# A change to a kernel

A Trainium2 kernel in raw Bass. Each change is traced through the code before it is run; then its result is given, and at the end why.

## The inputs

From the reference program:

~~~python
D_MODEL = 1024
BATCH = 1
SEQ = 256
DEPTH = 1
N_META = 16
BLOCK = 128
D_FF = 2816
EPS = 1e-6
NEG_INF = -1e30
MLA_HEADS = 8
MLA_Q_RANK = 256
MLA_KV_RANK = 128
MLA_NOPE_DIM = 64
MLA_ROPE_DIM = 32
MLA_QK_DIM = MLA_NOPE_DIM + MLA_ROPE_DIM
MLA_V_DIM = 64
ROPE_THETA = 10000.0
FOX_HEADS = 8
FOX_HEAD_DIM = 64
D_MIX = MLA_HEADS * MLA_V_DIM + FOX_HEADS * FOX_HEAD_DIM
IN_SPLITS = (MLA_Q_RANK, MLA_KV_RANK, MLA_ROPE_DIM, 3 * FOX_HEADS * FOX_HEAD_DIM, FOX_HEADS)
D_IN = sum(IN_SPLITS)
HG_HEADS = 8
HG_DK = 128
HG_DV = D_MODEL // HG_HEADS
HG_KW = HG_HEADS * HG_DK
HG_VW = HG_HEADS * HG_DV
HG_CHUNK = 32
CONV_WIDTH = D_MODEL
CONV_K = 31
IN_SIZES = (HG_KW, HG_KW, HG_VW, HG_VW, CONV_WIDTH, CONV_WIDTH, D_MODEL, D_MODEL)
IN_SPLITS_2 = tuple(int(s) for s in np.cumsum(IN_SIZES)[:-1])
N_IN = sum(IN_SIZES)
PEER_HEADS = 8
PEER_NKEYS = 128
PEER_EXPERTS = PEER_NKEYS * PEER_NKEYS
PEER_DQ = 256
PEER_TOPK = 16
PEER_BLOCK = 128
_drawn_inputs = setup_inputs
def setup_inputs(seed=0):
    out = dict(first_inputs(seed))
    for name, value in second_inputs(seed + 1).items():
        if name != "x":
            out[name + "_2"] = value
    return out
def setup_inputs(seed=0):
    import zlib
    import numpy as np
    out = dict(_drawn_inputs(seed))
    spreads = {}
    factors = {'g_ffn1': 5.328,
     'g_mix': 5.182,
     'g_cq': 8.0,
     'g_ckv': 8.0,
     'g_q_mla': 8.0,
     'g_k_mla': 8.0,
     'g_q_fox': 8.0,
     'g_k_fox': 8.0,
     'g_ffn2': 6.301,
     'ada_b_2': 3.912,
     'norm1_g_2': 8.0,
     'hg_norm_g_2': 45.881,
     'conv_b_2': 64.0,
     'conv_ln_g_2': 64.0,
     'conv_ln_b_2': 64.0,
     'norm2_g_2': 59.456,
     'final_g_2': 7.932}
    for name, (base, spread) in spreads.items():
        noise = np.random.default_rng([zlib.crc32(name.encode()), seed]).standard_normal(out[name].shape)
        drawn = base * np.exp(spread * noise) if base else spread * noise
        out[name] = jnp.asarray(drawn.astype(out[name].dtype))
    for name, factor in factors.items():
        out[name] = (out[name] * factor).astype(out[name].dtype)
    return out
~~~

## The kernel

This version passes the check below. Parts that the changes do not touch are left out, as marked.

~~~python
from contextlib import ExitStack
import numpy as np
import concourse.bass as bass
from concourse import mybir
F32 = mybir.dt.float32
F32R = mybir.dt.float32r
U32 = mybir.dt.uint32
ACT = mybir.ActivationFunctionType
ALU = mybir.AluOpType
AX_X = mybir.AxisListType.X
P = 128
D = 1024
KT = D // P
SEQ = 256
N_META = 16
T = N_META + SEQ
X0 = N_META
TT = SEQ // P
D_FF = 2816
FT = D_FF // P
EPS = 1e-6
HEADS = 8
QK = 96
NOPE = 64
ROPE = 32
HD = 64
# ... lines 27 to 32 left out
RING = 4
# ... lines 34 to 36 left out
ADA_Q = 4
# ... lines 38 to 61 left out
BASE = {}
_at = 0
for _name, _n in PARTS:
    BASE[_name] = _at
# ... lines 66 to 75 left out
N_COLS = _at
# ... lines 77 to 88 left out
        at = CON[name][0]
# ... lines 90 to 106 left out
    for at in (NOPE, NOPE + half):
# ... lines 108 to 123 left out
def runs(base, n, peel=0):
    at, out = base, []
# ... lines 126 to 134 left out
def each_piece(eng, base, n, body, peel=0):
    for at, turns in runs(base, n, peel):
# ... lines 137 to 142 left out
def program(nc, a, out):
    ctx = ExitStack()
    with ctx:
        def sb(name, shape, dt=F32):
            return ctx.enter_context(nc.sbuf_tensor(name, shape, dt))
        def sem(name):
            return ctx.enter_context(nc.semaphore(name))
        pairs = nc.dram_tensor("pairs", (NKEYS * NKEYS, 2 * D), F32, kind="Internal").ap()
        ps = ctx.enter_context(nc.psum_tensor("ps", [P, 8, 512], F32))
# ... lines 152 to 155 left out
        cols = sb("cols", [P, N_COLS])
        con = sb("con", [P, N_CONSTS])
        masks = sb("masks", [P, (len(LEVELS) - 1) * P], U32)
        rstd = sb("rstd", [P, T])
# ... lines 160 to 164 left out
        eps = sb("eps", [P, 1])
        warm = sb("warm", [P, 1])[:, :]
# ... lines 167 to 170 left out
        def place(at=None):
            if at is not None:
                spot[0] = at
        def view(*shape):
            n = int(np.prod(shape))
            assert spot[0] + n <= ARENA, (spot[0], n)
            v = arena[:, spot[0]:spot[0] + n]
            spot[0] += n
            names = "abcd"[:len(shape)]
            if len(shape) == 1:
                return v
            return v.rearrange(f"p ({' '.join(names)}) -> p {' '.join(names)}",
                               **dict(zip(names, shape)))
# ... lines 184 to 187 left out
        def C(name):
            at, n = CON[name]
            return con[:, at:at + n]
        def V(name, k=0, n=1):
            return cols[:, COL[name] + k:COL[name] + k + n]
# ... lines 193 to 198 left out
        split = spot[0]
        w_hi, w_hi_f = parts("w_hi", 4, HALF)
        w_lo, _ = parts("w_lo", 4, HALF)
        u_hi, u_hi_f = parts("u_hi", KT, T)
        u_lo, _ = parts("u_lo", KT, T)
        parts_end = spot[0]
        glu_lo, _ = parts("glu_lo", FT, T)
        act_g = view(RING, T)
        act_end = spot[0]
        place(phase)
        sq = view(KT, T)
        praw = view(12, T)
        assert spot[0] <= split, "the second feed-forward's first weights are split while the heads' outputs are used"
        lat_sq = act_g
# ... lines 213 to 218 left out
        ckvn = view(T)
        cumz = view(T)
# ... lines 221 to 226 stand in the diff
        fk = view(HEADS // 2, T)
        vM = view(3, HEADS * HD)
        vF = view(3, HEADS * HD)
# ... lines 230 to 310 left out
        part_u = sb("part_u", [P, 2, TT, TOPK], U32)
        eidx = sb("eidx", [P, HEADS * TT * TOPK], U32)
# ... lines 313 to 318 stand in the diff
        small_in = sem("small_in")
        final_in = sem("final_in")
# ... lines 321 to 324 left out
        set_up = sem("set_up")
# ... lines 326 to 328 left out
        sq_done = sem("sq_done")
        ss_done = sem("ss_done")
        sqrt_done = sem("sqrt_done")
        rstd_done = sem("rstd_done")
        u_scaled = sem("u_scaled")
        u_done = sem("u_done")
        hi_done = sem("hi_done")
        lo_done = sem("lo_done")
        half_used = sem("half_used")
        u_hi_done = sem("u_hi_done")
        u_lo_done = sem("u_lo_done")
        glu_made = sem("glu_made")
        glu_high = sem("glu_high")
        keys_in = sem("keys_in")
        silu_done = sem("silu_done")
        glu_done = sem("glu_done")
        down_done = sem("down_done")
        h_done = sem("h_done")
        proj_ev = sem("proj_ev")
        fv_ev = sem("fv_ev")
        lat_mm = sem("lat_mm")
        lat_sqrt = sem("lat_sqrt")
# ... lines 351 to 442 left out
        gain_mm = sem("gain_mm")
        out_done = sem("out_done")
# ... lines 445 to 451 stand in the diff
        GATES = [ACT.Silu, ACT.Sigmoid, ACT.Sigmoid]
# ... lines 453 to 455 left out
        LEVEL_BANKS = [2, 0]
# ... lines 457 to 459 left out
        def half_number(part, piece, e):
            return (piece - GAPS[part]) * 2 + e
# ... lines 462 to 465 left out
        NORM_COLS = [slice(0, T), slice(0, T), xc, xc, xc]
# ... lines 467 to 486 left out
        def _(sp):
            sp.dma_start(h[:, :, :], a["x_t"]).then_inc(x_in, 16)
            def load(piece, slot):
                sp.wait_ge(used, piece - (RING - 1))
                src = a["stream"][piece] if isinstance(piece, int) else \
                    a["stream"][bass.ds(piece, 1)].rearrange("o p m -> p (o m)")
                sp.dma_start(ring[:, slot, :], src).then_inc(landed[slot], 16)
            def load_ada(kt, q):
                sp.wait_ge(ada_step, kt * ADA_Q + (q + 3))
                n = kt * ADA_Q + q
                src = a["ada"][n] if isinstance(n, int) else a["ada"][bass.ds(n, 1)].rearrange("o p w -> p (o w)")
                sp.dma_start(ada_ring[:, q % 2, :], src).then_inc(ada_in[q % 2], 16)
            def pair_up(block):
                first = block * P if isinstance(block, int) else bass.ds(block * P, P)
# ... lines 501 to 516 left out
            first = RING + KT // 2 * 2 * RING
# ... lines 518 to 545 left out
        def _(pool):
            pool.memset(eps[:, :], EPS).then_inc(set_up, 1)
            for q in range(ADA_Q):
                pool.memset(ada_acc[:, q, :], 0.0).then_inc(ada_step, 1)
            def low(k, piece, slot, e):
                half = slot % 2 * 2 + e
                pool.wait_ge(hi_done, half_number(k, piece, e + 1))
                if e:
                    pool.wait_ge(lo_done, piece + (1 - GAPS[k]))
                    if isinstance(piece, int) and piece in (BASE["ffn2"], BASE["w_b"]):
                        pool.wait_ge(used, piece)
                _, lo, hi = w_parts(k)
                pool.tensor_tensor(lo[:, half, :], ring[:, slot, e * HALF:(e + 1) * HALF], hi[:, half, :], ALU.subtract
                                   ).then_inc(used if e else lo_done, 1)
# ... lines 560 to 564 left out
            pool.wait_ge(h_done, 3 * KT)
# ... lines 566 to 573 left out
            for n in range(ROWS):
# ... lines 575 to 581 left out
                elif SLOT_AT[n] >= ARENA_SLOTS:
                    pool.wait_ge(q_mm, q_pieces(RING_HEADS[SLOT_AT[n] - ARENA_SLOTS]))
                pool.indirect_dma_start(slot_of(n), None, pairs, bass.IndirectOffsetOnAxis(ap=eidx[:, n:n + 1], axis=0)
# ... lines 585 to 592 stand in the diff
                    act.wait_ge(landed[slot], turn * 16 + 16)
                if not isinstance(n, int) or n >= 4:
                    act.wait_ge(half_used, n - 3)
                half = slot % 2 * 2 + e
                act.activation(w_parts(k)[0][:, half, :], ring[:, slot, e * HALF:(e + 1) * HALF], ACT.Copy).then_inc(hi_done, 1)
            def high2(k, piece, slot, turn):
                for e in range(2):
                    high(k, piece + 2, (slot + 2) % RING, turn + (slot + 2) // RING, e)
# ... lines 601 to 621 stand in the diff
                act.wait_ge(ss_done, n + 1)
                act.activation(rstd[:, 0:w], ps[:, 0, 0:w], ACT.Sqrt, bias=eps[:, :]).then_inc(sqrt_done, 1)
            def ffn(k):
# ... lines 625 to 633 stand in the diff
                t = n % TT
                act.wait_ge(pT_mm, n + 1)
# ... lines 636 to 639 left out
                act.activation(probsT[:, n % 2, 0:full, :],
                               ps[:, bank, 0:full * P].rearrange("p (a b) -> p a b", b=P), ACT.Copy)
                act.activation(probsT[0:N_META, n % 2, full, :], ps[0:N_META, bank, full * P:full * P + P], ACT.Copy
                               ).then_inc(pT_ev, 1)
            def head_out(n):
                hd, t = divmod(n, TT)
                half = HD * (hd % 2)
# ... lines 647 to 683 stand in the diff
                           ).then_inc(fstat_sqrt, 1)
            for b in range(4):
                act.wait_ge(q_raw_mm, b + 1)
                src = ps[0:QK, HEAD_BANKS[b], :].rearrange("p (a t) -> p a t", a=2)
                act.activation(qm[0:QK, 2 * b:2 * b + 2, :], src, ACT.Copy, scale=V("g_q")[0:QK])
                act.activation(qsq[0:QK, 2 * b:2 * b + 2, :], src, ACT.Square).then_inc(q_raw_ev, 1)
            for hd in range(HEADS):
                act.wait_ge(k_raw_mm, hd + 1)
                src = ps[0:NOPE, HEAD_BANKS[hd % 4], 0:T]
                act.activation(km[0:NOPE, hd, :], src, ACT.Copy, scale=V("g_k")[0:NOPE])
                act.activation(ksq[0:NOPE, hd, :], src, ACT.Square).then_inc(k_raw_ev, 1)
            act.wait_ge(mstat_mm, 1)
            act.activation(mrms[:, 0:32], ps[:, 6, 0:32], ACT.Sqrt, bias=eps[:, :]).then_inc(mstat_sqrt, 1)
# ... lines 697 to 699 left out
            for t in range(3):
                n = P if t < 2 else N_META
                act.activation(vM[0:n, t, :], ps[0:n, t, :], ACT.Copy).then_inc(vm_ev, 1)
            fr = slice(FL_ROW, FL_ROW + HEADS)
            act.wait_ge(z_done, 3)
            act.activation(logf[fr, 1, :], logf[fr, 1, :], ACT.Exp, scale=-1.0).then_inc(f_exp, 1)
            act.wait_ge(f_exp, 1)
            act.activation(logf[fr, 2, :], logf[fr, 1, :], ACT.Ln, bias=1.0).then_inc(f_ln, 1)
            units = 2 * HEADS * TT
            for n in range(units):
# ... lines 710 to 714 left out
                act.activation(probs[:, n % 4, 0:keys_n], ps[:, n % 3, 0:keys_n], ACT.Exp,
                               bias=nmx[:, n:n + 1], scale=q_scale(hd, t),
# ... lines 717 to 721 left out
            probs_out(units - 2)
            head_out(units - 3)
# ... lines 724 to 734 stand in the diff
            for r in (1, 2):
                act.activation(lb[:, r], lb[:, r], ACT.Exp).then_inc(lb_e, 1)
            act.dma_start(keys, a["keys"]).then_inc(keys_in, 16)
            u_high(3)
            def z_copy(to, fn, piece, slot, turn):
                for e in range(2):
                    act.wait_ge(half_used, half_number(1, piece, e + 1))
# ... lines 742 to 768 left out
            act.activation(key, pre, ACT.Identity, scale=-1.0, bias=1.0).then_inc(f_done, 1)
            act.wait_ge(half_used, half_number(1, BASE["z_gate"] - 1, 2))
# ... lines 771 to 778 left out
            act.activation(sq2[:, :, :], z[:, 0], ACT.Square).then_inc(ln_act, 1)
# ... lines 780 to 782 left out
            act.activation(rstd[:, 0:SEQ], ps[:, LN_BANK, 0:SEQ], ACT.Sqrt, bias=eps[:, :]).then_inc(ln_act, 1)
# ... lines 784 to 790 left out
            act.activation(cv_hi[:, :, :], z[:, 0], ACT.Copy).then_inc(cv_hi_done, 1)
# ... lines 792 to 799 left out
            for b in range(4):
                act.wait_ge(oh_mm, b + 1)
                flat = slice(2 * b, 2 * b + 2)
                act.activation(o_h[:, flat, :].rearrange("p h t -> p (h t)"), ps[:, b, :], ACT.Copy).then_inc(oh_ev, 1)
                act.activation(sq2[:, flat, :].rearrange("p h t -> p (h t)"), ps[:, b, :], ACT.Square).then_inc(oh_ev, 1)
# ... lines 805 to 807 left out
            act.activation(o_rms, ps[:, 0, 0:2 * HEADS], ACT.Sqrt, bias=eps[:, :]).then_inc(on_act, 1)
# ... lines 809 to 815 left out
            for m in range(KT):
                late(12 + m)
                act.wait_ge(merged, m + 1)
                act.activation(m_hi[:, m, :], gates[:, 1, m, :], ACT.Copy).then_inc(m_hi_done, 1)
            norm(4, before=[lambda n=n: late(n) for n in range(20, 24)])
            def tok_copy(n):
                act.wait_ge(tok_mm, n + 1)
                act.activation(hf[:, n // 2, n % 2 * 512:n % 2 * 512 + 512], ps[:, 6 + n % 2, :], ACT.Copy).then_inc(tok_ev, 1)
# ... lines 824 to 826 left out
            def first_head(t):
                c = slice(t * P, (t + 1) * P)
                for e in range(2):
                    act.wait_ge(q_mm, t * 2 + e + 1)
                    act.activation(qh[:, 0, e, c], ps[:, e, c], ACT.Copy).then_inc(q_ev, 1)
# ... lines 832 to 836 left out
            def half_head(hd, e):
# ... lines 838 to 840 left out
                act.activation(qh[:, hd % 2, e, :], ps[:, q_bank(hd) + e, 0:SEQ], ACT.Copy).then_inc(q_ev, 1)
# ... lines 842 to 853 left out
            def mean_root(t):
                act.wait_ge(fin_step, FINAL_STEPS * t + 3)
                act.activation(fin[:, 2 * t + 1:2 * t + 2], fin[:, 2 * t:2 * t + 1], ACT.Sqrt, bias=eps[:, :],
                               scale=1.0 / D).then_inc(fin_act, 1)
            for g, group in enumerate(GROUPS):
# ... lines 859 to 863 left out
                for n in range(group.start, group.stop):
# ... lines 865 to 867 left out
                    act.activation(diag[:, n % DIAGS, :], ident, ACT.Copy, scale=wts[:, w:w + 1]).then_inc(diag_made, 1)
# ... lines 869 to 874 left out
                if g == GAIN_AFTER + 1:
                    act.wait_ge(gain_mm, 1)
                    for half in range(2):
                        act.activation(y_gain[:, half * 512:half * 512 + 512], ps[:, 6 + half, :], ACT.Copy).then_inc(tok_ev, 1)
# ... lines 879 to 882 left out
        def _(dve):
            steps = {}
            def then(ins, s):
                steps[s.name] = steps.get(s.name, 0) + 1
                ins.then_inc(s, 1)
                dve.wait_ge(s, steps[s.name])
            dve.wait_ge(cols_in, 16)
# ... lines 890 to 896 stand in the diff
                    dve.wait_ge(u_hi_done, KT * n + k + 1)
                    dve.tensor_tensor(u_lo[:, k, 0:w], u[:, k, 0:w], u_hi_f[:, k, 0:w], ALU.subtract).then_inc(u_lo_done, 1)
                def shifted(k):
                    dve.wait_ge(u_scaled, KT * (n - 3) + k + 1)
                    dve.tensor_scalar(u[:, k, 0:w], u[:, k, 0:w], shift(k), None, ALU.add).then_inc(u_done, 1)
                dve.wait_ge(sqrt_done, n + 1)
                dve.reciprocal(rstd[:, 0:w], rstd[:, 0:w]).then_inc(rstd_done, 1)
# ... lines 904 to 923 stand in the diff
                dve.wait_ge(hi_done, half_number(k, piece, 1))
                dve.tensor_tensor(w_lo[:, half, :], ring[:, slot, 0:HALF], w_hi_f[:, half, :], ALU.subtract).then_inc(lo_done, 1)
            def low2(k, piece, slot):
                low(k, piece + 2, (slot + 2) % RING)
            def ada_add(kt, q):
                dve.wait_ge(ada_in[q % 2], kt * 32 + (q // 2 * 16 + 16))
                dve.wait_ge(ada_step, kt * ADA_Q + (q + 1))
                dve.scalar_tensor_tensor(ada_acc[:, q, :], ada_ring[:, q % 2, :], silu_c[:, bass.ds(kt, 1)],
                                         ada_acc[:, q, :], ALU.mult, ALU.add).then_inc(ada_step, 1)
            def ffn(k):
                base = BASE["ffn2" if k else "ffn1"]
                w = SEQ if k else T
# ... lines 936 to 951 stand in the diff
                        low2(k, piece, piece % RING)
                else:
                    n = FT // (2 * RING)
# ... lines 955 to 959 left out
                    for piece in range(n * 2 * RING, FFN_P):
                        if piece < FT:
                            body(piece, piece % RING)
                        elif piece < FFN_P - 1:
                            low2(k, piece, piece % RING)
                        if piece % 2 and piece < KT * ADA_Q:
                            ada_add(piece // (2 * RING), piece % (2 * RING) // 2)
                c = slice(0, T) if k == 0 else xc
                for m in range(KT):
# ... lines 969 to 983 stand in the diff
            for k in range(2):
                dve.scalar_tensor_tensor(cqn[:, k, :], praw[:, k, xc], V("g_cq", k), lat_rms[:, 0, xc], ALU.mult, ALU.mult
                                         ).then_inc(lat_done, 1)
            dve.scalar_tensor_tensor(ckvn, praw[:, 2, :], V("g_ckv"), lat_rms[:, 1, :], ALU.mult, ALU.mult
# ... lines 988 to 997 left out
            dve.wait_ge(half_used, half_number(0, BASE["w_out"], 0))
            dve.tensor_scalar(km[pr, :, :], pe_all, V("g_k")[pr], None, ALU.mult).then_inc(kpe_done, 1)
# ... lines 1000 to 1002 left out
            dve.reciprocal(frms[0:N_META, 32:40], frms[0:N_META, 32:40]).then_inc(frec, 1)
# ... lines 1004 to 1044 left out
            then(dve.tensor_tensor_scan(cumz[fr, :], C("ones")[fr, 0:1].broadcast_to([HEADS, T]), logf[fr, 3, :], 0.0,
                                        ALU.mult, ALU.add), cum_done)
# ... lines 1047 to 1055 left out
            def scale_p(n):
# ... lines 1057 to 1059 left out
                dve.reciprocal(rinv[:, n:n + 1], rsum[:, n:n + 1]).then_inc(rinv_done, 1)
# ... lines 1061 to 1065 left out
            for n in range(units):
# ... lines 1067 to 1069 left out
                if n % 2 and n >= units // 2:
                    ada_add(KT // 2 + n // 8, n // 2 % ADA_Q)
# ... lines 1072 to 1080 stand in the diff
            ffn(1)
            norm(3, lambda k: gain1[:, k:k + 1], lambda k: ada[:, k:k + 1])
            dve.wait_ge(ada_mm, 2)
            then(dve.tensor_tensor(ada[:, 24:48], ps[:, 1, 24:48], V("ada_b", 24, 24), ALU.add), ada_done)
            then(dve.scalar_tensor_tensor(gain2[:, :], ada[:, 32:40], 1.0, V("norm2", 0, KT), ALU.add, ALU.mult), ada_done)
# ... lines 1086 to 1112 left out
            def z_low(n):
# ... lines 1114 to 1116 left out
                dve.wait_ge(hi_done, half_number(1, piece, e + 1))
# ... lines 1118 to 1151 left out
            def level_out(n):
# ... lines 1153 to 1155 left out
                src = ps[:, LEVEL_BANKS[n % 2]:LEVEL_BANKS[n % 2] + 2, :].rearrange("p k t -> p (k t)")
# ... lines 1157 to 1388 left out
        def _(pe):
# ... lines 1390 to 1394 left out
            def split_tile(dst, k, piece, slot, e, w, ready=None, x=(u_hi, u_lo)):
                half = slot % 2 * 2 + e
                hi, lo, _ = w_parts(k)
                parts_ready(k, piece, e)
                for b in range(KT):
                    if ready:
                        ready(b)
                    block = slice(b * P, (b + 1) * P)
                    pe.matmul(dst, hi[:, half, block], x[0][:, b, 0:w], start=(b == 0), stop=False)
                    pe.matmul(dst, hi[:, half, block], x[1][:, b, 0:w], start=False, stop=False)
                    mm = pe.matmul(dst, lo[:, half, block], x[0][:, b, 0:w], start=False, stop=(b == KT - 1))
                mm.then_inc(half_used, 1)
            def blk(slot, b):
                return ring[:, slot, b * P:(b + 1) * P]
            LAG = 3
            def square_mean(n, k):
# ... lines 1411 to 1417 stand in the diff
                for k in range(first, KT):
                    square_mean(n, k)
            def ffn(k):
                base = BASE["ffn2" if k else "ffn1"]
                w = SEQ if k else T
                def up(piece, slot, turn):
                    f = piece - (base - FT * k)
                    if not (k == 0 and isinstance(piece, int) and piece < RING):
                        pe.wait_ge(glu_done, f - (RING - 1))
# ... lines 1427 to 1435 stand in the diff
                    f = (piece - (base + FT)) * 2
                    for e in range(2):
                        half = slot % 2 * 2 + e
                        parts_ready(k, piece, e)
                        first = isinstance(f, int) and f + e == 0
# ... lines 1441 to 1447 left out
                        mm.then_inc(half_used, 1)
# ... lines 1449 to 1452 left out
                for m in range(KT):
                    block = slice(m * P, (m + 1) * P)
                    for e in range(2):
                        half = last % 2 * 2 + e
                        hi, lo = glu_hi[:, FT - 2 + e, 0:w], glu_lo[:, FT - 2 + e, 0:w]
                        pe.matmul(ps[:, m, 0:w], w_hi[:, half, block], hi, start=False, stop=False)
# ... lines 1459 to 1465 stand in the diff
                pe.sem_inc(half_used, 1)
            def ada_sums(first, end):
                pe.wait_ge(ada_step, KT * ADA_Q + ADA_Q)
                flat = ada_acc.rearrange("p q w -> p (q w)")
# ... lines 1470 to 1491 stand in the diff
            pe.wait_ge(proj_ev, 9)
            for p in range(2):
                piece = BASE["w_in"] + 6 + p
                for e in range(2):
                    half = piece % 2 * 2 + e
                    parts_ready(0, piece, e)
                    for b in range(2):
                        k = p * 4 + e * 2 + b
                        wide = slice(b * 512, (b + 1) * 512)
                        for t, (at, n) in enumerate(token_tiles(0, 3)):
                            pe.matmul(ps[0:n, t, :], u_hi[:, k, at:at + n], w_hi[:, half, wide], start=(k == 0), stop=False)
                            pe.matmul(ps[0:n, t, :], u_lo[:, k, at:at + n], w_hi[:, half, wide], start=False, stop=False)
# ... lines 1504 to 1509 stand in the diff
                for s, (at, n) in enumerate(tiles):
                    for j in range(4):
                        col = 16 * kind + s * 8 + j * 2
                        mm = pe.matmul(ps[0:n, 6, col:col + 2], sq[:, 4 * kind + j, at:at + n], two, start=True, stop=True)
# ... lines 1514 to 1519 stand in the diff
                    for k in range(2):
# ... lines 1521 to 1534 left out
            def fox_key(j):
                if j:
                    pe.wait_ge(fox_done, (4, 8, 9)[j - 1])
                spread(ps[:, FK_BANKS[j], :], frms, 1, j, token_tiles(0, 3)).then_inc(fk_mm, 1)
# ... lines 1539 to 1546 left out
            pe.wait_ge(fv_ev, 3)
# ... lines 1548 to 1595 left out
            def scores_of(n):
# ... lines 1597 to 1611 left out
                pe.matmul(ps[:, n % 3, keys_n - P:keys_n], ident, C("neg_mask"), start=False, stop=True).then_inc(s_mm, 1)
            def turn_probs(n):
# ... lines 1614 to 1621 left out
                pe.transpose(ps[0:N_META, bank, full * P:(full + 1) * P],
                             probs[:, n % 4, full * P:full * P + N_META], ident).then_inc(pT_mm, 1)
# ... lines 1624 to 1646 left out
            for p in range(4):
# ... lines 1648 to 1650 left out
                for e in range(2):
                    m = 2 * p + e
                    for b in range(KT):
                        mm = pe.matmul(ps[:, m, 0:SEQ], blk(slot, e * KT + b), oT[:, b, 0:SEQ], start=(b == 0), stop=(b == KT - 1))
# ... lines 1655 to 1662 stand in the diff
            def z_piece(piece, slot, turn):
                m = (piece - BASE["z"]) * 2
                for e in range(2):
                    if not isinstance(m, int) or m + e >= 4:
                        pe.wait_ge(z_ev, m + e - 3)
                    first = isinstance(m, int) and m + e == 0
                    split_tile(ps[:, Z_BANKS[slot % 2 * 2 + e], 0:SEQ], 1, piece, slot, e, SEQ,
                               (lambda b: pe.wait_ge(u_lo_done, 3 * KT + b + 1)) if first else None)
            each_piece(pe, BASE["z"], 16, z_piece, peel=2)
            pe.wait_ge(ada_done, 4)
            for p in range(4):
                piece = BASE["zi"] + p
                slot = piece % RING
                for e in range(2):
# ... lines 1677 to 1687 left out
                    mm.then_inc(half_used, 1)
# ... lines 1689 to 1765 left out
            def last_product(name, first, x, ready=None):
                for m in range(KT):
# ... lines 1768 to 1770 left out
                    elif first < 2 * KT or m < 4:
                        pe.wait_ge(dense_ev, first + m - 3)
                    else:
                        pe.wait_ge(h_done, 3 * KT + m - 3)
# ... lines 1775 to 1815 left out
            def first_head(t):
                slot = BASE["wq"] % RING
                c = slice(t * P, (t + 1) * P)
                if t == 0:
                    pe.wait_ge(landed[slot], BASE["wq"] // RING * 16 + 16)
# ... lines 1821 to 1827 stand in the diff
                    pe.wait_ge(q_mm, q_pieces(0))
                    pe.sem_inc(used, 1)
# ... lines 1830 to 1902 left out
def layout(x):
# ... lines 1904 to 1908 left out
    w_in = f["w_in"][0]
# ... lines 1910 to 1922 left out
    cols = np.zeros((P, N_COLS), np.float32)
# ... lines 1924 to 1962 left out
~~~

## The check

Each version is built for the chip and then run in the instruction-level simulator with its race detector on. The run must end, and the outputs must be finite and agree with the reference within bounds. A version can fail by a data race, a semaphore race, a deadlock, NaN or inf, wrong values, a read of memory that it has not written, or a refusal by the build. The simulator fills memory that was never written with NaN and refuses most reads of bytes that still belong to an earlier tile. The race detector takes semaphore waits and drains, with what follows from them, as order. Queue order serves between TensorE's matmuls and transposes, except in the row-tile case below; on another engine it does not order a compute instruction's write after an earlier compute instruction's read, whatever the distance. It also counts as data races, when nothing orders them, two engines on one PSUM bank and 32-partition quadrant, reads included; two matmuls from different row tiles of one tiling mode into one bank and quadrant; and two Pool instructions in which different Q7 cores both read or both write the same 16 partitions, the cores being counted from each operand's start partition. A wait on an engine's compute instruction covers its earlier compute instructions. Most reads of SBUF or PSUM bytes last written under another tensor's name are refused, padding included.

## Change 1, to the kernel above

~~~diff
--- before.py
+++ after.py
@@ -221,6 +221,7 @@
         ncumz = view(T)
         logf = view(4, T)
         pe_sq = view(T)
+        rtok = view(3)
         assert spot[0] <= act_end - RING * T
         place(split)
         fqz = view(HEADS, SEQ)
@@ -313,6 +314,9 @@
         landed = [sem(f"weights_landed{i}") for i in range(RING)]
         used = sem("weights_used")
         x_in = sem("x_in")
+        gate_scaled = sem("gate_scaled")
+        proj_sq = sem("proj_sq")
+        rt_ev = sem("rt_ev")
         cols_in = sem("cols_in")
         con_in = sem("con_in")
         mask_in = sem("mask_in")
@@ -445,7 +449,10 @@
         assert N_PIECES % RING == 2
         block = ctx.enter_context(nc.Block())
         xc = slice(X0, T)
-        PROJ_BANKS = 6
+        PROJ_BANKS = [1, 2, 3, 4, 5, 0, 1, 2, 0, 3, 4, 5]
+        PROJ_HELD = [0, 0, 0, 0, 0, 0, 1, 2, 6, 3, 4, 5]
+        STAT_BANKS = [7, 0, 0, 0, 0]
+        RAW_GAINS = ["g_ffn1", "g_mix", "g_ffn2"]
         HEAD_BANKS = [3, 4, 5, 7]
         FK_BANKS = [2, 0, 1, 2]
         NORM_BANKS = [0, 1, 2, 6]
@@ -585,8 +592,8 @@
                                         ).then_inc(landing(n)[0], 16)
         @block.scalar
         def _(act):
+            act.dma_start(cols[:, :], a["cols"]).then_inc(cols_in, 16)
             act.dma_start(con[:, :], a["con"]).then_inc(con_in, 16)
-            act.dma_start(cols[:, :], a["cols"]).then_inc(cols_in, 16)
             def high(k, piece, slot, turn, e):
                 n = half_number(k, piece, e)
                 if e == 0:
@@ -601,21 +608,30 @@
             def u_high(n):
                 w = NORM_COLS[n].stop - NORM_COLS[n].start
                 for k in range(KT):
-                    act.wait_ge(u_done, KT * n + k + 1)
+                    act.wait_ge(u_done, KT * (n - 3) + k + 1)
                     act.activation(u_hi[:, k, 0:w], u[:, k, 0:w], ACT.Copy).then_inc(u_hi_done, 1)
+            def raw_high(n, k):
+                c = NORM_COLS[n]
+                if n:
+                    act.wait_ge(h_done, KT * (n - 1) + k + 1)
+                act.activation(u_hi[:, k, 0:c.stop - c.start], h[:, k, c], ACT.Copy, scale=V(RAW_GAINS[n], k)
+                               ).then_inc(u_hi_done, 1)
+            def raw_square(n, k):
+                c = NORM_COLS[n]
+                act.activation(sq[:, k, 0:c.stop - c.start], h[:, k, c], ACT.Square).then_inc(sq_done, 1)
+            def raw_root(n):
+                w = NORM_COLS[n].stop - NORM_COLS[n].start
+                act.wait_ge(ss_done, n + 1)
+                act.activation(rstd[:, 0:w], ps[:, STAT_BANKS[n], 0:w], ACT.Sqrt, bias=eps[:, :]).then_inc(sqrt_done, 1)
             def norm(n, between=(), before=()):
                 c = NORM_COLS[n]
                 w = c.stop - c.start
-                if n == 0:
-                    act.wait_ge(x_in, 16)
-                    act.wait_ge(set_up, 1)
                 dst = sq if n < 3 else sq2
                 act.activation(warm, eps[:, :], ACT.Sqrt)
                 for k in range(KT):
                     if k < len(before):
                         before[k]()
-                    if n:
-                        act.wait_ge(h_done, KT * (n - 1) + k + 1)
+                    act.wait_ge(h_done, KT * (n - 1) + k + 1)
                     act.activation(dst[:, k, 0:w], h[:, k, c], ACT.Square).then_inc(sq_done, 1)
                 for part in between:
                     part()
@@ -625,9 +641,11 @@
                 base = BASE["ffn2" if k else "ffn1"]
                 w = SEQ if k else T
                 def body(piece, slot, turn):
-                    act.wait_ge(half_used, half_number(k, piece, 1))
-                    act.activation(act_g[:, slot, 0:w], ps[:, 2 * slot, 0:w], ACT.Silu).then_inc(silu_done, 1)
-                    high2(k, piece, slot, turn)
+                    ahead = piece + 2, (slot + 2) % RING, turn + (slot + 2) // RING
+                    high(k, *ahead, 0)
+                    act.wait_ge(gate_scaled, piece - (base - FT * k) + 1)
+                    act.activation(act_g[:, slot, 0:w], act_g[:, slot, 0:w], ACT.Silu).then_inc(silu_done, 1)
+                    high(k, *ahead, 1)
                 each_piece(act, base, FT, body, peel=0 if k else RING)
                 each_piece(act, base + FT, FFN_P - FT - 1, lambda *piece: high2(k, *piece))
             def probs_out(n):
@@ -647,37 +665,55 @@
                 act.wait_ge(o_mm, n + 1)
                 act.activation(oT[half:half + HD, hd // 2, t * P:(t + 1) * P],
                                ps[half:half + HD, 5 + n % 2, 0:P], ACT.Copy).then_inc(o_ev, 1)
-            norm(0, [lambda: high(0, 0, 0, 0, 0), lambda: high(0, 0, 0, 0, 1)])
-            u_high(0)
+            act.wait_ge(set_up, 1)
+            act.activation(warm, eps[:, :], ACT.Sqrt)
+            act.wait_ge(cols_in, 16)
+            act.wait_ge(x_in, 16)
+            for k in range(KT // 2):
+                raw_high(0, k)
+            high(0, 0, 0, 0, 0)
+            for k in range(KT // 2, KT):
+                raw_high(0, k)
+            high(0, 0, 0, 0, 1)
+            for k in range(KT):
+                raw_square(0, k)
             for e in range(2):
                 high(0, 1, 1, 0, e)
-            act.wait_ge(cols_in, 16)
+            raw_root(0)
             act.activation(silu_c[:, :], V("c", 0, KT), ACT.Silu).then_inc(silu_c_done, 1)
             ffn(0)
-            norm(1, [lambda: high2(0, BASE["w_in"] - 1, (BASE["w_in"] - 1) % RING, (BASE["w_in"] - 1) // RING)])
+            act.activation(warm, eps[:, :], ACT.Sqrt)
+            for k in range(KT):
+                raw_high(1, k)
+                raw_square(1, k)
+            high2(0, BASE["w_in"] - 1, (BASE["w_in"] - 1) % RING, (BASE["w_in"] - 1) // RING)
+            raw_root(1)
             act.dma_start(wuq[:, :, :], a["wuq"]).then_inc(small_in, 16)
             act.dma_start(wuk, a["wuk"]).then_inc(small_in, 16)
             act.dma_start(wuv, a["wuv"]).then_inc(small_in, 16)
             act.dma_start(masks[:, :], a["masks"]).then_inc(mask_in, 16)
-            u_high(1)
+            def proj_square(i):
+                if i != 3:
+                    act.wait_ge(proj_ev, i + 1)
+                    act.activation(lat_sq[:, i, :] if i < 3 else sq[:, i - 4, :], praw[:, i, :], ACT.Square).then_inc(proj_sq, 1)
             for i in range(12):
                 piece = BASE["w_in"] + i // 2
-                act.wait_ge(half_used, half_number(0, piece, i % 2 + 1))
-                src = ps[:, i % PROJ_BANKS, 0:T]
-                copy = act.activation(praw[:, i, :], src, ACT.Copy)
-                if i == 3:
-                    copy.then_inc(proj_ev, 1)
-                else:
-                    act.activation(lat_sq[:, i, :] if i < 3 else sq[:, i - 4, :], src, ACT.Square).then_inc(proj_ev, 1)
                 high(0, piece + 2, (piece + 2) % RING, (piece + 2) // RING, i % 2)
+                if i >= 2:
+                    proj_square(i - 2)
                 if i == 8:
                     act.wait_ge(lat_mm, 1)
                     act.activation(lat_rms[:, 0, :], ps[:, 6, 0:T], ACT.Sqrt, bias=eps[:, :]).then_inc(lat_sqrt, 1)
                     act.activation(lat_rms[:, 1, :], ps[:, 7, 0:T], ACT.Sqrt, bias=eps[:, :]).then_inc(lat_sqrt, 1)
+            for i in (10, 11):
+                proj_square(i)
+            act.activation(rtok[:, 0:2], ps[:, 7, T:T + 2], ACT.Copy).then_inc(rt_ev, 1)
+            act.activation(rtok[0:N_META, 2:3], ps[0:N_META, 7, T + 2:T + 3], ACT.Copy).then_inc(rt_ev, 1)
+            act.wait_ge(rt_ev, 2)
             act.wait_ge(half_used, half_number(0, BASE["w_out"], 0))
             for t in range(3):
                 n = P if t < 2 else N_META
-                act.activation(vF[0:n, t, :], ps[0:n, t, :], ACT.Copy).then_inc(fv_ev, 1)
+                act.activation(vF[0:n, t, :], ps[0:n, t, :], ACT.Copy, scale=rtok[0:n, t:t + 1]).then_inc(fv_ev, 1)
             act.wait_ge(fstat_mm, 1)
             act.activation(frms[:, 0:32], ps[:, 6, 0:32], ACT.Sqrt, bias=eps[:, :]).then_inc(fstat_sqrt, 1)
             act.activation(frms[0:N_META, 32:40], ps[0:N_META, 6, 32:40], ACT.Sqrt, bias=eps[0:N_META, :]
@@ -724,11 +760,15 @@
             probs_out(units - 1)
             head_out(units - 2)
             head_out(units - 1)
-            for piece in range(BASE["ffn2"], BASE["ffn2"] + 2):
-                for e in range(2):
-                    high(1, piece, piece % RING, piece // RING, e)
-            norm(2)
-            u_high(2)
+            act.activation(warm, eps[:, :], ACT.Sqrt)
+            for k in range(KT):
+                raw_high(2, k)
+                raw_square(2, k)
+                if k in (3, 5):
+                    piece = BASE["ffn2"] + (k - 3) // 2
+                    for e in range(2):
+                        high(1, piece, piece % RING, piece // RING, e)
+            raw_root(2)
             ffn(1)
             norm(3, [lambda: high2(1, BASE["z"] - 1, (BASE["z"] - 1) % RING, (BASE["z"] - 1) // RING)])
             act.wait_ge(lb_step, 3)
@@ -890,7 +930,18 @@
             then(dve.tensor_tensor(lb[:, 0], V("lb0", 0, KT), V("lb1", 0, KT), ALU.max), lb_step)
             then(dve.tensor_tensor(lb[:, 1], V("lb0", 0, KT), lb[:, 0], ALU.subtract), lb_step)
             then(dve.tensor_tensor(lb[:, 2], V("lb1", 0, KT), lb[:, 0], ALU.subtract), lb_step)
-            def norm(n, gain, shift=None, split=True):
+            def raw_low(n, k):
+                c = NORM_COLS[n]
+                w = c.stop - c.start
+                dve.wait_ge(u_hi_done, KT * n + k + 1)
+                dve.scalar_tensor_tensor(u_lo[:, k, 0:w], h[:, k, c], V(RAW_GAINS[n], k), u_hi_f[:, k, 0:w],
+                                         ALU.mult, ALU.subtract).then_inc(u_lo_done, 1)
+            def raw_rstd(n):
+                w = NORM_COLS[n].stop - NORM_COLS[n].start
+                dve.wait_ge(sqrt_done, n + 1)
+                dve.reciprocal(rstd[:, 0:w], rstd[:, 0:w]).then_inc(rstd_done, 1)
+                dve.wait_ge(rstd_done, n + 1)
+            def norm(n, gain, shift, split=True):
                 c = NORM_COLS[n]
                 w = c.stop - c.start
                 def u_low(k):
@@ -904,20 +955,14 @@
                 dve.wait_ge(rstd_done, n + 1)
                 for k in range(KT):
                     ins = dve.scalar_tensor_tensor(u[:, k, 0:w], h[:, k, c], gain(k), rstd[:, 0:w], ALU.mult, ALU.mult)
-                    if shift is None:
-                        ins.then_inc(u_done, 1)
-                        if k >= 2:
-                            u_low(k - 2)
-                    else:
-                        ins.then_inc(u_scaled, 1)
-                        if k:
-                            shifted(k - 1)
-                        if split and k >= 3:
-                            u_low(k - 3)
-                if shift is not None:
-                    shifted(KT - 1)
+                    ins.then_inc(u_scaled, 1)
+                    if k:
+                        shifted(k - 1)
+                    if split and k >= 3:
+                        u_low(k - 3)
+                shifted(KT - 1)
                 if split:
-                    for k in range(KT - 2 if shift is None else KT - 3, KT):
+                    for k in range(KT - 3, KT):
                         u_low(k)
             def low(k, piece, slot):
                 half = slot % 2 * 2
@@ -936,16 +981,20 @@
                 def body(piece, slot):
                     f = piece - (base - FT * k)
                     g = act_g[:, slot, 0:w]
+                    dve.wait_ge(half_used, half_number(k, piece, 1))
+                    dve.tensor_tensor(g, ps[:, 2 * slot, 0:w], rstd[:, 0:w], ALU.mult).then_inc(gate_scaled, 1)
+                    low2(k, piece, slot)
                     dve.wait_ge(silu_done, f + 1)
+                    dve.tensor_tensor(g, g, rstd[:, 0:w], ALU.mult).then_inc(glu_made, 1)
                     dve.wait_ge(half_used, half_number(k, piece, 2))
+                    dve.wait_ge(glu_made, f * 2 + 1)
                     dve.tensor_tensor(g, g, ps[:, 2 * slot + 1, 0:w], ALU.mult).then_inc(glu_made, 1)
-                    dve.wait_ge(glu_made, f + 1)
+                    dve.wait_ge(glu_made, f * 2 + 2)
                     dve.tensor_copy(glu_hi[:, bass.ds(piece - base, 1), 0:w].rearrange("p o t -> p (o t)"), g).then_inc(glu_high, 1)
                     dve.wait_ge(glu_high, f + 1)
                     dve.tensor_tensor(glu_lo[:, bass.ds(piece - base, 1), 0:w].rearrange("p o t -> p (o t)"), g,
                                       glu_hi_f[:, bass.ds(piece - base, 1), 0:w].rearrange("p o t -> p (o t)"), ALU.subtract
                                       ).then_inc(glu_done, 1)
-                    low2(k, piece, slot)
                 if k:
                     each_piece(dve, base, FT, lambda piece, slot, turn: body(piece, slot))
                     for piece in range(base + FT, base + FFN_P - 1):
@@ -969,15 +1018,29 @@
                     dve.wait_ge(down_done, KT * k + m + 1)
                     dve.scalar_tensor_tensor(h[:, m, c], ps[:, m, 0:w], 0.5, h[:, m, c], ALU.mult, ALU.add
                                              ).then_inc(h_done, 1)
+                    if k == 0 and m:
+                        raw_low(1, m - 1)
+                if k == 0:
+                    raw_low(1, KT - 1)
                 low2(k, base + FFN_P - 1, (base + FFN_P - 1) % RING)
+            for k in range(KT // 2):
+                raw_low(0, k)
             low(0, 0, 0)
-            norm(0, lambda k: V("g_ffn1", k))
+            for k in range(KT // 2, KT):
+                raw_low(0, k)
             low(0, 1, 1)
+            raw_rstd(0)
             dve.wait_ge(silu_c_done, 1)
             ffn(0)
-            norm(1, lambda k: V("g_mix", k))
-            for n in range(2 * ADA_Q):
+            raw_rstd(1)
+            for i in range(12):
+                dve.wait_ge(half_used, half_number(0, BASE["w_in"] + i // 2, i % 2 + 1))
+                dve.tensor_tensor(praw[:, i, :], ps[:, PROJ_BANKS[i], 0:T], rstd[:, 0:T], ALU.mult).then_inc(proj_ev, 1)
+                if i % 2:
+                    ada_add(KT // 2 + i // 2 // ADA_Q, i // 2 % ADA_Q)
+            for n in range(6, 2 * ADA_Q):
                 ada_add(KT // 2 + n // ADA_Q, n % ADA_Q)
+            dve.wait_ge(proj_ev, 12)
             dve.wait_ge(lat_sqrt, 2)
             dve.reciprocal(lat_rms[:, :, :], lat_rms[:, :, :]).then_inc(mrec_done, 1)
             dve.wait_ge(mrec_done, 1)
@@ -1072,9 +1135,13 @@
             for m in range(KT):
                 dve.wait_ge(wo_mm, m + 1)
                 dve.tensor_tensor(h[:, m, xc], h[:, m, xc], ps[:, m, 0:SEQ], ALU.add).then_inc(h_done, 1)
-            for piece in range(BASE["ffn2"], BASE["ffn2"] + 2):
-                low(1, piece, piece % RING)
-            norm(2, lambda k: V("g_ffn2", k))
+                if m in (4, 6):
+                    piece = BASE["ffn2"] + (m - 4) // 2
+                    low(1, piece, piece % RING)
+                if m:
+                    raw_low(2, m - 1)
+            raw_low(2, KT - 1)
+            raw_rstd(2)
             dve.wait_ge(ada_mm, 1)
             then(dve.tensor_tensor(ada[:, 0:24], ps[:, 1, 0:24], V("ada_b", 0, 24), ALU.add), ada_done)
             then(dve.scalar_tensor_tensor(gain1[:, :], ada[:, 8:16], 1.0, V("norm1", 0, KT), ALU.add, ALU.mult), ada_done)
@@ -1411,7 +1478,7 @@
                 w = NORM_COLS[n].stop - NORM_COLS[n].start
                 src = sq if n < 3 else sq2
                 pe.wait_ge(sq_done, KT * n + k + 1)
-                mm = pe.matmul(ps[:, 0, 0:w], C("mean_d"), src[:, k, 0:w], start=(k == 0), stop=(k == KT - 1))
+                mm = pe.matmul(ps[:, STAT_BANKS[n], 0:w], C("mean_d"), src[:, k, 0:w], start=(k == 0), stop=(k == KT - 1))
                 if k == KT - 1:
                     mm.then_inc(ss_done, 1)
             def norm(n, first=0):
@@ -1427,9 +1494,19 @@
                     first = isinstance(piece, int) and piece == base
                     if k and isinstance(piece, int) and piece == base + 2:
                         pe.wait_ge(ada_done, 1)
+                    if k and first:
+                        pe.wait_ge(h_done, KT + 2 * slot + 1)
                     for e in range(2):
+                        if k == 0 and isinstance(piece, int) and piece == RING - 1 and e:
+                            pe.wait_ge(sqrt_done, 1)
                         split_tile(ps[:, 2 * slot + e, 0:w], k, piece, slot, e, w,
                                    (lambda b: pe.wait_ge(u_lo_done, KT * 2 * k + b + 1)) if first and e == 0 else None)
+                        if first and e == 1 - k:
+                            if k == 0:
+                                pe.wait_ge(con_in, 16)
+                            norm(2 * k)
+                            if k:
+                                ada_sums(0, 24)
                 each_piece(pe, base, FT, up, peel=0 if k else RING)
                 pe.wait_ge(glu_done, FT * (k + 1))
                 def down(piece, slot, turn):
@@ -1459,7 +1536,7 @@
                         pe.matmul(ps[:, m, 0:w], w_hi[:, half, block], lo, start=False, stop=False)
                         mm = pe.matmul(ps[:, m, 0:w], w_lo[:, half, block], hi, start=False, stop=(e == 1))
                     mm.then_inc(down_done, 1)
-                    if m >= LAG:
+                    if k and m >= LAG:
                         square_mean(2 * k + 1, m - LAG)
                 pe.wait_ge(down_done, KT * (k + 1))
                 pe.sem_inc(half_used, 1)
@@ -1470,22 +1547,28 @@
                 for m in range(first, end):
                     mm = pe.matmul(ps[:, 1, m:m + 1], flat[:, m * P:(m + 1) * P], C("ones")[:, 0:1], start=True, stop=True)
                 mm.then_inc(ada_mm, 1)
-            pe.wait_ge(con_in, 16)
-            norm(0)
             ffn(0)
-            norm(1, KT - LAG)
             def token_tiles(first, n):
                 return [(first + s * P, min(P, T - first - s * P)) for s in range(n)]
             for p in range(6):
                 piece = BASE["w_in"] + p
                 for e in range(2):
                     i = 2 * p + e
-                    if i >= PROJ_BANKS:
-                        pe.wait_ge(proj_ev, i - PROJ_BANKS + 1)
-                    split_tile(ps[:, i % PROJ_BANKS, 0:T], 0, piece, piece % RING, e, T,
+                    if PROJ_HELD[i]:
+                        pe.wait_ge(proj_ev, PROJ_HELD[i])
+                    elif PROJ_BANKS[i]:
+                        pe.wait_ge(h_done, PROJ_BANKS[i] + 1)
+                    else:
+                        pe.wait_ge(sqrt_done, 2)
+                    split_tile(ps[:, PROJ_BANKS[i], 0:T], 0, piece, piece % RING, e, T,
                                (lambda b: pe.wait_ge(u_lo_done, KT + b + 1)) if i == 0 else None)
+                    if i == 0:
+                        norm(1)
                 if p == 2:
-                    pe.wait_ge(proj_ev, 3)
+                    pe.wait_ge(proj_sq, 3)
+                    pe.wait_ge(rstd_done, 2)
+                    for t, (at, n) in enumerate(token_tiles(0, 3)):
+                        pe.matmul(ps[0:n, 7, T + t:T + t + 1], rstd[0:1, at:at + n], C("ones")[0:1, 0:1], start=True, stop=True)
                     for k in range(2):
                         pe.matmul(ps[:, 6, 0:T], C("mean_256"), lat_sq[:, k, :], start=(k == 0), stop=(k == 1))
                     pe.matmul(ps[:, 7, 0:T], C("mean_128"), lat_sq[:, 2, :], start=True, stop=True).then_inc(lat_mm, 1)
@@ -1504,6 +1587,7 @@
                             mm = pe.matmul(ps[0:n, t, :], u_hi[:, k, at:at + n], w_lo[:, half, wide], start=False, stop=(k == KT - 1))
                     mm.then_inc(half_used, 1)
             pe.wait_ge(proj_ev, 12)
+            pe.wait_ge(proj_sq, 11)
             pe.wait_ge(lat_sqrt, 2)
             two = C("mean_64").rearrange("p (e d) -> p d e", e=2)[:, 0, :]
             for kind, tiles in ((0, token_tiles(X0, 2)), (1, token_tiles(0, 3))):
@@ -1514,6 +1598,7 @@
             mm.then_inc(fstat_mm, 1)
             pe.wait_ge(small_in, 16 * 3)
             pe.wait_ge(lat_done, 3)
+            pe.wait_ge(rt_ev, 2)
             for b in range(4):
                 for i in range(2):
                     hd = 2 * b + i
@@ -1655,8 +1740,6 @@
                     mm.then_inc(wo_mm, 1)
                 pe.wait_ge(wo_mm, 2 * p + 2)
                 pe.sem_inc(used, 1)
-            norm(2)
-            ada_sums(0, 24)
             ffn(1)
             norm(3, KT - LAG)
             ada_sums(24, 48)
@@ -1821,7 +1904,7 @@
                 for e in range(2):
                     for b in range(KT):
                         if t == 0 and e == 0:
-                            pe.wait_ge(u_done, 4 * KT + b + 1)
+                            pe.wait_ge(u_done, KT + b + 1)
                         mm = pe.matmul(ps[:, e, c], blk(slot, e * KT + b), u[:, b, c], start=(b == 0), stop=(b == KT - 1))
                     mm.then_inc(q_mm, 1)
                 if t == TT - 1:
~~~

### Trace

1. Hunks in order.
 - `rtok = view(3)` goes after `pe_sq`, under `spot[0] <= act_end - RING * T`.
 - New semaphores `gate_scaled`, `proj_sq`, `rt_ev`.
 - `PROJ_BANKS`/`PROJ_HELD` become lists; `STAT_BANKS = [7,0,0,0,0]`; `RAW_GAINS`.
 - ACT: the `cols` DMA goes first; `u_high` counts from n-3; `raw_high`, `raw_square`, `raw_root` are new; the ffn body runs Silu on `act_g`; projection copies move to DVE; `rtok` scales `vF`; norm 2 is raw.
 - DVE: `raw_low`, `raw_rstd`, two more multiplies per ffn piece, projection evacuation, `raw_low` inside the down and w_out loops.
 - PE: statistics matmuls inside `up`, new bank waits, transposed rstd into bank 7 columns T..T+2, `rt_ev` wait, `u_done` base KT.

2. Mathematics. Raw norm splits h·g, and rstd is per token (column), so W(h·g)·rstd equals the old product. Gate: `ps*rstd` then Silu. Up: `g*rstd*ps_up`. Projections: `ps*rstd`. vF is token-major, so its scale is a per-partition `rtok`. All three consumers of raw u carry the factor once.

3. Start-up. ACT waits `set_up`, `cols_in`, `x_in`, then writes `u_hi` 0..3, high(0,0), 4..7, high, squares, high(1), then `raw_root(0)`, which needs `ss_done` 1. DVE `raw_low(0,k)` reads h after `u_hi_done` k+1, which follows ACT's `x_in` wait. DVE `low(0,0,0)` waits `hi_done` 1, issued after `u_hi` 3, which does not wait for DVE. No cycle.

4. PE piece 0: e=0 writes bank 0, e=1 writes bank 1; then `first and e == 1` waits `con_in` and runs norm(0) into bank 7. norm needs `sq_done` 1..8; ACT's squares follow only high(0,0,..,1), which is n<4 and needs only `landed`. Pieces 1, 2 use banks 2-5. Piece 3 e=0 uses bank 6, and e=1 is bank 7: `pe.wait_ge(sqrt_done, 1)` covers ACT's read of bank 7. For piece 2, ACT high comes in `body(0)`, after raw_root. Silu of c sits between; no PE need. Closed.

5. ffn(0) body, piece 0. ACT: high(2,e0), with n=4 waiting `half_used` 1; then `gate_scaled` 1. DVE: `half_used` 1, multiply, low2 for piece 2 (waits hi e0, done before ACT's gate wait), then `silu_done`. ACT high e1 waits `half_used` n-3 = 2; Pool's low takes e1. PE reaches `half_used` 2 without DVE's later work. Does DVE's low2 overwrite w_lo still in use? It waits `hi_done` for the same half, which itself waited `half_used` n-3. That closes it. Is the landing guard `if e == 0` kept? Yes: e=0 comes first, then e=1.

6. `act_g` order. DVE writes g at slot; the slot's last readers four pieces earlier are DVE's own glu_lo tensor_tensor. Does a same-engine write after read need order? `glu_high`, f-3's wait covers the copy, and the glu_lo subtract at f-4 is followed by later waits: at piece f, DVE waits `half_used` for piece f e=0, and PE issued piece f after `glu_done >= f-3`, covering piece f-4's subtract. For ffn(1), f starts at 22 and `glu_done` covers similarly. For f<4 in ffn(0) there is no earlier reader. The `glu_made` counts f*2+1 and f*2+2 match two increments per piece; across ffn(1) f continues at 22, giving 45. Silu in place: ACT waits `gate_scaled`, DVE waits `silu_done`. Second multiply in place is waited. Good. PE reuse of banks through `glu_done` also covers the gate read.

7. Down of ffn(0). DVE writes h m, then `raw_low(1, m-1)` waits `u_hi_done` 8+m. ACT `raw_high(1,k)` waits `h_done` k+1, and writes `u_hi` that ffn(0)'s up read; `h_done` follows down matmuls on PE, later than up. u_lo likewise. ACT then squares `sq` over `phase` space; raw_square reads h after the same wait. What did `sq` overlay? The old norm wrote it at the same point, after `h_done` k+1; now k+1 is also the wait, and PE's square mean of norm 0 in sq ended before. If sq overlays glu_hi, m=0's write at `h_done` 1 needs all down matmuls reading those: the assert text and `place(phase)` leave it unseen, but the old code also wrote `sq[0]` at `h_done` 1, so the requirement is unchanged in time.

8. Is the last piece's `down_done` wait followed by `half_used`? ACT's high2 of `w_in - 1+2` waits half_used after all squares. PE: after all m, `down_done` 8, `sem_inc(half_used)`. DVE's final low2 comes after `raw_low(1,7)`, which waits on `raw_high(1,7)`; ACT's high2 follows. No cycle.

9. Projections. i=0 bank 1 waits `h_done` 2, the DVE read of bank 1. i=0 e=0 then norm(1) into bank 0: does it wait for DVE's read of bank 0 (`h_done` 1)? `sq_done` 9 follows ACT's `h_done` 1 wait, and h_done 2 covers it. i=1..4: banks 2-5 wait `h_done` 3..6. i=5: bank 0 waits `sqrt_done` 2. i=6: bank 1 held 1. i=7: bank 2 held 2. i=8: bank 0 held 6. i=9,10,11: banks 3,4,5 held 3,4,5. The order of `proj_ev` matches i. Correct.

10. Banks 6 and 7 at p=2: last read by DVE at `h_done` 7, 8. PE waits `rstd_done` 2, after DVE's ffn h writes. `proj_sq` 3 means squares 0..2: ACT loops to i=4 doing proj_square(2); its highs wait half_used for half_number-3, so i=4 (piece w_in+4, e0) needs the half from two pieces back, which PE passes before p=2 ends. Fine.

11. The rstd transposes use `start=True` on bank 7, then mean_128 with `start=True` on columns 0..T-1. T=272, columns 272..274; clearing bits does not clear data, and these single-shot groups never accumulate. The third has n=16. K=1 matmuls at row 0: is the row tile a different one? lhsT of one partition occupies row tile (0) of 32 rows, while mean_128 uses K=128. The rule is different row tiles of one tiling mode; the Trainium skill's PSUM page speaks of different row tiles colliding, and these all start at row 0, so none differ. Is `C("ones")[0:1,0:1]` present? ones is used elsewhere with `[:, 0:1]`. fp32 rhs matches fp32 rstd.

12. ACT reads rtok from bank 7 after i=10,11: ACT waited `lat_mm` at i=8, which covers earlier PE matmuls. Does PE write bank 7 again before ACT reads? fstat uses bank 6; heads use HEAD_BANKS with 7, and `pe.wait_ge(rt_ev, 2)` precedes. Bank 6 fstat waits `lat_sqrt` 2. DVE reads rstd while unaltered until norm 2, closed.

13. vF matmuls write banks 0..2 after `proj_ev` 9: covers i=6, 7, 8 in banks 1, 2, 0. `praw` writes by DVE: fstat waits `proj_sq` 11 (12 minus i=3). `sq[:, i-4]` overwriting norm-1 squares: i=4's ACT square waits `proj_ev` 5, which follows norm(1) on PE. `lat_sq = act_g` is free. Does `praw` overlay something in use? praw follows sq in the phase arena and may lie over glu regions; its first write follows PE `half_used` of w_in, after all downs. But DVE `cqn` reading praw waits `proj_ev` 12. fox reads of praw are later in DVE order.

14. ada: six adds in the loop at i odd, n=0..5, then 6,7: same sequence. `lat_sqrt` comes at ACT i=8, which needs `lat_mm`. SP's ada loads are unchanged.

15. `rtok` overlay: it extends a region before `act_end - RING*T`, beyond which `act_g` starts; glu_lo lies below, read through down(0). rtok is written after. `logf` and others precede it, unmoved. Its writer is ACT, reader ACT after `rt_ev`.

16. Norm 2. ACT `raw_high(2,k)` waits `h_done` 8+k+1 and writes `u_hi`; do head tensors overlay u_hi (`place(split)` holds `fqz`)? Parts lie from `split`, so fqz, fk, vM, vF overlay w_hi, w_lo, u_hi, u_lo.

 `h_done` 9 follows w_out matmul m=0, after all scores. oT and probs might lie there: oT is read by PE for m=1..7 after `raw_high(2,0)`.

 Previously `high(1,...)` wrote w_hi first, and u_high only after the whole norm. The assert names "the heads' outputs" as kept off the split weights only: sq and praw end `<= split`. If oT sits under u_hi, early writes corrupt it. oT's placement is in the left-out lines.

17. PE in `up` for k=1, first: `h_done` KT+2*slot+1. ffn2's start slot: piece 0 at slot s writes banks 2s, 2s+1. The bases decide it. e=0 waits h_done 8+2s+1, covering bank 2s; bank 2s+1 at e=1 needs 8+2s+2. For k=1, norm runs after e=0 (`e == 1 - k` = 0), into bank 0; norm(2) waits all `sq_done` 24, following `h_done` 16, so bank 2s+1 is clear by then. ada_sums goes to bank 1 after. If s=0, norm(2) would overwrite bank 0's gate result before DVE reads it; `KT + 2*slot + 1` written generally suggests s≠0.

 FFN_P = 33, w_in has 8 pieces (41), w_out starts 41 or after, wo 4 pieces: ffn2 = 45, slot 1, plus zero offset if the list is ffn1, w_in, w_out. Banks 2, 3: safe. Banks 4-7 for pieces 46, 47; piece 48, slot 0, uses banks 0, 1, with `base+2`=47 waiting `ada_done` 1; that covers bank 1 and, since DVE passed `raw_rstd(2)`, bank 0.

18. DVE in w_out loop: m=4 calls `low(1,45)`, waiting `hi_done`, which ACT issues after k=3 (needs `h_done` 12, done at m=3). m=6 waits piece 46, issued after k=5. Pool's e=1 lows wait `used` for BASE ffn2, which is `pe.sem_inc(used)` after the four w_out pieces; `hi_done` for e=1 does not wait on it. DVE's m loop depends on `wo_mm`, on `hi_done` at m=4 and m=6, and on `u_hi_done` in `raw_low(2, m-1)`. High needs `half_used` n-3 = old halves. No cycle.

19. Later `u_done`: norms 3 and 4 count u_done from 0, so `u_high(3)` uses KT*0 and first_head KT*1. Consistent; rstd, `ss_done` and `sqrt_done` stay n+1. Other u_done users are unseen; the z path uses `u_lo_done` 3*KT, still raised by norm 0, 1, 2.

20. Weighing. Counts, banks and waits close wherever printed. The riskiest new access is `raw_high(2, k)` on u_hi while w_out still reads `oT`, closed only if oT lies outside the parts, which the assert's wording about the heads' outputs supports. The bank-7 hand-off closes by `rt_ev`. The forecast is a pass, with the unseen overlay as the main doubt.

Verdict before the run: it passes the check (chance of passing: 66 in 100).

### Result

The version passed the check. It also gave the right result on a Trainium2 chip.

## Why change 1 passed

A near version failed with a data race:

~~~text
PsumBankConflict: PSUM bank conflict (core 0): Activation READ(ps) and the earlier DVE READ(ps) both use PSUM bank 7, partitions 0-31, and nothing orders them: the earlier instruction is DVE instruction #205 and engine Activation is only synchronized with DVE instructions through #200.
Prior Instruction I-4790 : DVE TensorCopy out=[dt.float32@arena_set+33538:[[34816, 16], [1, 1]]] in=[dt.float32@ps_set+3858:[[4096, 16], [1, 1]]]  update:S[rt_ev]++1
[cut]
~~~

From that version to this one:

~~~diff
--- before.py
+++ after.py
@@ -317,5 +317,4 @@
         gate_scaled = sem("gate_scaled")
         proj_sq = sem("proj_sq")
-        rt_mm = sem("rt_mm")
         rt_ev = sem("rt_ev")
         cols_in = sem("cols_in")
@@ -709,4 +708,6 @@
             for i in (10, 11):
                 proj_square(i)
+            act.activation(rtok[:, 0:2], ps[:, 7, T:T + 2], ACT.Copy).then_inc(rt_ev, 1)
+            act.activation(rtok[0:N_META, 2:3], ps[0:N_META, 7, T + 2:T + 3], ACT.Copy).then_inc(rt_ev, 1)
             act.wait_ge(rt_ev, 2)
             act.wait_ge(half_used, half_number(0, BASE["w_out"], 0))
@@ -1038,8 +1039,4 @@
                 if i % 2:
                     ada_add(KT // 2 + i // 2 // ADA_Q, i // 2 % ADA_Q)
-                if i == 8:
-                    dve.wait_ge(rt_mm, 1)
-                    dve.tensor_copy(rtok[:, 0:2], ps[:, 7, T:T + 2]).then_inc(rt_ev, 1)
-                    dve.tensor_copy(rtok[0:N_META, 2:3], ps[0:N_META, 7, T + 2:T + 3]).then_inc(rt_ev, 1)
             for n in range(6, 2 * ADA_Q):
                 ada_add(KT // 2 + n // ADA_Q, n % ADA_Q)
@@ -1570,11 +1567,10 @@
                 if p == 2:
                     pe.wait_ge(proj_sq, 3)
+                    pe.wait_ge(rstd_done, 2)
+                    for t, (at, n) in enumerate(token_tiles(0, 3)):
+                        pe.matmul(ps[0:n, 7, T + t:T + t + 1], rstd[0:1, at:at + n], C("ones")[0:1, 0:1], start=True, stop=True)
                     for k in range(2):
                         pe.matmul(ps[:, 6, 0:T], C("mean_256"), lat_sq[:, k, :], start=(k == 0), stop=(k == 1))
                     pe.matmul(ps[:, 7, 0:T], C("mean_128"), lat_sq[:, 2, :], start=True, stop=True).then_inc(lat_mm, 1)
-                    pe.wait_ge(rstd_done, 2)
-                    for t, (at, n) in enumerate(token_tiles(0, 3)):
-                        mm = pe.matmul(ps[0:n, 7, T + t:T + t + 1], rstd[0:1, at:at + n], C("ones")[0:1, 0:1], start=True, stop=True)
-                    mm.then_inc(rt_mm, 1)
             pe.wait_ge(proj_ev, 9)
             for p in range(2):
@@ -1603,4 +1599,5 @@
             pe.wait_ge(small_in, 16 * 3)
             pe.wait_ge(lat_done, 3)
+            pe.wait_ge(rt_ev, 2)
             for b in range(4):
                 for i in range(2):
~~~

The most fragile place is PSUM bank 7, which carries both the latent mean and, in columns 272 to 274, the transposed rstd.

The near version let DVE copy those columns after `dve.wait_ge(rt_mm, 1)`. ACT reads the same bank in `act.activation(lat_rms[:, 1, :], ps[:, 7, 0:T], ...)` after `lat_mm`. Neither of these two reads waits for the other; ACT is ordered only after earlier DVE work, through #200 in the message.

The message names I-4790, a DVE copy at ps_set+3858. That is 7*512 + 272 + 2, the 16-partition third tile. The other side is an Activation read, likely that Sqrt, since the later ACT code first waits for `rt_ev`. Its columns differ, but the check counts bank and 32-partition quadrant, reads included. The Trainium skill's PSUM page reports ScalarE-read against VectorE-read colliding on a chip. The near version on a chip: not run.

Here `act.activation(rtok[:, 0:2], ps[:, 7, T:T + 2], ACT.Copy)` and its partner put both reads on ACT. The rstd matmuls now precede mean_128, so `act.wait_ge(lat_mm, 1)` covers them as well. `pe.wait_ge(rt_ev, 2)` holds the head matmuls, which reuse bank 7, until ACT has read.

The trace in hindsight. The forecast was right. Step 12 decided it: `lat_mm` before ACT's reads, `rt_ev` before bank 7 is reused. It asked only about PE writes and never whether another engine reads bank 7, which is the near version's fault.

Step 16 is false in "fqz, fk, vM, vF overlay w_hi, w_lo, u_hi, u_lo". From `split` these four take 2048 + 1088 + 1536 + 1536 = 6208 words, while w_hi and w_lo take at least 8192 if `parts` uses a word per element (its lines are left out); u_hi and u_lo are not reached.

Step 16's `oT` doubt and step 17's slot 1 rested on left-out lines. The run found no fault in either.

To carry over. When a small result is parked in spare columns of a PSUM bank, list every engine that reads or writes that bank and quadrant, reads against reads included.
